# A change to a kernel

A Trainium2 kernel in raw Bass. Each change is traced through the code before it is run; then its result is given, and at the end why.

## The inputs

From the reference program:

~~~python
D_MODEL = 1024
BATCH = 1
SEQ = 1024
DEPTH = 1
DEC_BATCH = 1
DEC_SEQ = 1024
PAST_LEN = 128
GRID_W = 64
D_ATTN = D_MODEL // 2
HEAD_DIM = 64
N_Q_HEADS = D_ATTN // HEAD_DIM
N_KV_HEADS = 2
Q_PER_KV = N_Q_HEADS // N_KV_HEADS
KV_WIDTH = N_KV_HEADS * HEAD_DIM
Q_BLOCK = 128
ROPE_THETA = 10000.0
ROPE_SECTION = HEAD_DIM // 2
QK_EPS = 1e-6
D_LRU = D_MODEL - D_ATTN
N_LRU_HEADS = 8
LRU_HEAD_DIM = D_LRU // N_LRU_HEADS
CONV_WIDTH = 4
CONV_LEFT = CONV_WIDTH // 2
LRU_C = 8.0
D_MIX = D_ATTN + D_LRU
D_IN_PROJ = D_ATTN + 2 * KV_WIDTH + 2 * D_LRU
N_GROUPS = 4
EXPERTS_PER_GROUP = 4
N_EXPERTS = N_GROUPS * EXPERTS_PER_GROUP
TOP_K = 2
D_EXPERT = 256
LN_EPS = 1e-5
DEEPNORM_ALPHA = (2.0 * DEPTH) ** 0.25
DEEPNORM_BETA = (8.0 * DEPTH) ** -0.25
kernel_name = 'hymba_rglru_axial_gqa_hmoe_encoder'
~~~

The reference program's inputs, by name, type and shape:

~~~text
x_prompt: float32 [1, 1024, 1024]
x_sample: float32 [1, 1024, 1024]
ln_in_g: float32 [1024]
ln_in_b: float32 [1024]
w_in: float32 [1, 1024, 1792]
conv_w: float32 [1, 4, 512]
conv_b: float32 [1, 512]
lru_wa: float32 [1, 2, 8, 64, 64]
lru_ba: float32 [1, 2, 8, 64]
lru_wx: float32 [1, 2, 8, 64, 64]
lru_bx: float32 [1, 2, 8, 64]
lru_lambda: float32 [1, 2, 512]
q_norm_g: float32 [1, 64]
k_norm_g: float32 [1, 64]
attn_out_g: float32 [1, 512]
lru_out_g: float32 [1, 512]
w_out: float32 [1, 1024, 1024]
ln1_g: float32 [1, 1024]
ln1_b: float32 [1, 1024]
router_wg: float32 [1, 1024, 4]
router_bg: float32 [1, 4]
router_we: float32 [1, 1024, 4, 4]
router_be: float32 [1, 4, 4]
exp_w1: float32 [1, 16, 1024, 256]
exp_w3: float32 [1, 16, 1024, 256]
exp_w2: float32 [1, 16, 256, 1024]
ln2_g: float32 [1, 1024]
ln2_b: float32 [1, 1024]
~~~

## The kernel

This version passes the check below. Parts that the changes do not touch are left out, as marked.

~~~python
from contextlib import ExitStack, contextmanager
import concourse.bass as bass
from concourse import mybir
F32 = mybir.dt.float32
BF16 = mybir.dt.bfloat16
F32R = mybir.dt.float32r
I32 = mybir.dt.int32
U32 = mybir.dt.uint32
ALU = mybir.AluOpType
ACT = mybir.ActivationFunctionType
AX = mybir.AxisListType.X
P = 128
D = 1024
KD = D // P
SEQS = 2
SEQ = 1024
T = SEQS * SEQ
# ... lines 18 to 22 left out
HD = 64
NQ = 8
NKV = 2
# ... lines 26 to 37 left out
DE = 256
KE = DE // P
RW = G + NE
MT = 2 * NT + NE
# ... lines 42 to 50 left out
    def __init__(self, eng, sem, done=0):
        self.eng, self.sem, self.done, self.n = eng, sem, done, 0
# ... lines 53 to 56 left out
def rsqrt(dve, link, x, y, t, wide=False):
# ... lines 58 to 73 left out
def build(nc, x, ln_in_g, ln_in_b, w_in, conv_w, conv_b, lru_wa, lru_ba, lru_wx, lru_bx, lru_lambda,
# ... lines 75 to 80 left out
    h1_dram = nc.dram_tensor("h1_dram", (T + P, D), F32, kind="Internal").ap()
    sum_dram = nc.dram_tensor("sum_dram", (T + P, D), F32, kind="Internal").ap()
# ... lines 83 to 85 left out
    with ExitStack() as whole:
        sb = lambda n, s, d=F32: whole.enter_context(nc.sbuf_tensor(n, s, d))
        ident = sb("ident", [P, P])
        identr = sb("identr", [P, P], F32R)
        logits = sb("logits", [P, NT, RW])
        with ExitStack() as kept:
# ... lines 92 to 96 left out
            sem = kept.enter_context(semaphores(nc, "k_"))
# ... lines 98 to 115 left out
            attend(nc, w_out, attn_out_g, lru_out_g, ln1_g, ln1_b, router_wg, router_bg, router_we,
                   router_be, ident, k_hi, k_lo, v_all, lru_dram, lru_sums, h_dram, q_dram, h1_dram, sum_dram,
                   logits, wq_hi[:].rearrange("p k n -> p (k n)")[:, 0:NQ * P].rearrange("p (h t) -> p h t", h=NQ), q_in)
        sb = lambda n, s, d=F32: whole.enter_context(nc.sbuf_tensor(n, s, d))
        lists = sb("lists", [P, MT + 3], U32)
        gates = sb("gates", [P, MT])
        tile_expert = sb("tile_expert", [P, MT], I32)
        split_at = sb("split_at", [P, MT], I32)
        pair_live = sb("pair_live", [P, MT // 2], I32)
        last_tile = sb("last_tile", [P, 1], I32)
        tables = (lists, tile_expert, split_at, pair_live, last_tile)
        with ExitStack() as kept:
            sb = lambda n, s, d=F32: kept.enter_context(nc.sbuf_tensor(n, s, d))
            up_w = [sb(n, [P, 2, KD, 2 * DE], d) for n, d in (("up_raw", F32), ("up_hi", F32R), ("up_lo", F32R))]
            down_w = [sb(n, [P, 2, KE, D], d) for n, d in (("down_raw", F32), ("down_hi", F32R), ("down_lo", F32R))]
            route(nc, ident, logits, gates, *tables, exp_w1, exp_w3, exp_w2, up_w, down_w)
            with semaphores(nc, "s_") as sem:
# ... lines 133 to 141 stand in the diff
    def sem(name):
        held.append(nc.alloc_semaphore(prefix + name))
        return held[-1]
    yield sem
    nc.clear_and_free_semaphores(held)
    nc.all_engine_barrier()
def row(ap, n):
    return ap.rearrange("(o n) -> o n", o=1).broadcast_to([P, n])
def project_xy(nc, x, ln_g, ln_b, w_in, ident, identr, xc_dram, y_dram, k_hi, k_lo, v_all, wq_raw, wq_hi, raw, wq_lo,
               spare, h_dram, ht_hi_dram, ht_lo_dram, lru_vectors, lru_rows, quarter_decay, nhalf_decay):
    with ExitStack() as ctx:
        sb = lambda n, s, d=F32: ctx.enter_context(nc.sbuf_tensor(n, s, d))
        ps = lambda n, s, d=F32: ctx.enter_context(nc.psum_tensor(n, s, d))
        sem = ctx.enter_context(semaphores(nc, "a_"))
        NF = 2 * FT
        NB = 4
        BW = NF * P // NB
# ... lines 159 to 161 left out
        g_b = sb("ln_in_g_b", [P, D])
        b_b = sb("ln_in_b_b", [P, D])
# ... lines 164 to 189 left out
        x_in = [sem(f"x_tile_loaded{j}") for j in range(2)]
# ... lines 191 to 215 left out
        block = ctx.enter_context(nc.Block())
        @block.sync
        def _(sp):
            w_rows = w_in[0].rearrange("(k p) n -> p k n", p=P)[:, :, QKVW:QKVW + NF * P]
            def load_tile(t):
                sp.dma_start(xt[t % 2], x[t * P:(t + 1) * P, :]).then_inc(x_in[t % 2], 16)
            for t in range(2):
                load_tile(t)
            for b in range(NB):
                if b == 0:
                    sp.dma_start(g_b[:], row(ln_g, D)).then_inc(ln_sem, 16)
                    sp.dma_start(b_b[:], row(ln_b, D)).then_inc(ln_sem, 16)
# ... lines 228 to 243 left out
        def _(pool):
            pool.memset(ident[:], 0.0).then_inc(id_sem, 1)
# ... lines 246 to 248 left out
            for t in range(2, NT):
                pool.wait_ge(hg_done, t + 1)
                pool.tensor_tensor(ht[t % 2], ht[t % 2], b_b[:], ALU.add).then_inc(h_done, 1)
        @block.tensor
        def _(pe):
# ... lines 254 to 262 left out
            def project(c, f):
# ... lines 264 to 270 left out
                cols = slice(f * P, (f + 1) * P)
# ... lines 272 to 282 left out
        def _(act):
            def split(b):
                cols = slice(b * BW, (b + 1) * BW)
                act.wait_ge(w_in_sem[b], 16)
                act.activation(w_hi[:, :, cols], raw[:, :, cols], ACT.Copy).then_inc(hi_made, 1)
            def normalise(c):
                act.wait_ge(stats_done, c)
                for j in range(2):
                    act.activation(xt[j], xt[j], ACT.Identity, bias=shift[:, j:j + 1], scale=rstd[:, j:j + 1])\
                       .then_inc(xn_done, 1)
            def turn(c):
                u = c % 2
                for j in range(2):
# ... lines 296 to 300 left out
                    act.activation(t_hi[u][:, j], tps[j][:], ACT.Copy).then_inc(hi_done, 1)
# ... lines 302 to 311 left out
            def evict(c, f):
                n = NF * c + f
                if f < FT:
# ... lines 315 to 317 left out
                    act.activation(xw[:, f, HALO:HALO + CH], acc[f % ACCS][:, 0:CH], ACT.Copy).then_inc(acc_free, 1)
# ... lines 319 to 354 left out
            for c in range(NC):
                for f in range(NF):
# ... lines 357 to 371 left out
                    if c == NC - 1 and f < FT:
                        for k in (2 * f, 2 * f + 1):
# ... lines 374 to 377 left out
                            act.activation(wq_hi[:, k, :], wq_raw[:, k, :], ACT.Copy).then_inc(wq_made, 1)
# ... lines 379 to 388 left out
        def _(dve):
            link = Chain(dve, dve_link)
            dve.wait_ge(id_sem, 2)
            dve.tensor_copy(identr[:], ident[:]).then_inc(id_sem, 1)
            def split(f):
                cols = slice(f * P, (f + 1) * P)
# ... lines 395 to 397 left out
            def norms(c):
                for j in range(2):
                    dve.wait_ge(x_in[j], 16 * c + 16)
# ... lines 401 to 413 left out
            def whole_norm():
                dve.wait_ge(ln_sem, 32)
                for t in range(2):
                    dve.scalar_tensor_tensor(ht[t], xt[t], mv[:, t, 0:1], g_b[:], ALU.subtract, ALU.mult).then_inc(hg_done, 1)
                    dve.wait_ge(hg_done, t + 1)
                    dve.scalar_tensor_tensor(ht[t], ht[t], rstd[:, t:t + 1], b_b[:], ALU.mult, ALU.add).then_inc(h_done, 1)
            def gain(c):
                for j in range(2):
# ... lines 422 to 425 left out
                    dve.tensor_tensor(ht[j], xt[j], g_b[:], ALU.mult).then_inc(hg_done, 1)
            def turn(c, j):
# ... lines 428 to 511 left out
        for n, src in enumerate((lru_ba, lru_bx)):
# ... lines 513 to 515 left out
def qkv_lru(nc, raw, w_hi, w_lo, spare, q_g, k_g, rope, identr, ht_hi_dram, ht_lo_dram, k_hi, k_lo, v_all, q_dram,
            lru_wa, lru_wx, xc_dram, y_dram, lru_dram, gb, quarter_decay, nhalf_decay, lru_sums, q_in):
    with ExitStack() as ctx:
        sb = lambda n, s, d=F32: ctx.enter_context(nc.sbuf_tensor(n, s, d))
        ps = lambda n, s, d=F32: ctx.enter_context(nc.psum_tensor(n, s, d))
        sem = ctx.enter_context(semaphores(nc, "b_"))
# ... lines 522 to 524 left out
        TILES = [NT - 1, NT - 2] + list(range(NT - 2))
# ... lines 526 to 529 left out
        g_b = sb("qk_g_b", [P, 2, HD])
# ... lines 531 to 553 left out
        ones = sb("ones_b", [P, 2])
# ... lines 555 to 564 left out
        rows_in = sem("qk_rows_loaded")
        tab_in = sem("rope_loaded")
        c_in = [sem(f"tile_loaded{u}") for u in range(2)]
        tables = sem("rope_tables_made")
# ... lines 569 to 585 left out
        x_in = [sem(f"lru_x_loaded{j}") for j in range(2)]
# ... lines 587 to 598 left out
        ones_made = sem("ones_made_b")
        squared = sem("lru_squared")
        last_sums = sem("last_sums_done")
        block = ctx.enter_context(nc.Block())
# ... lines 603 to 605 left out
        def _(sp):
            def load_c(t):
# ... lines 608 to 610 left out
                for dst, src in ((c_hi, ht_hi_dram), (c_lo, ht_lo_dram)):
                    sp.dma_start(dst[u][:].rearrange("p k t -> p (k t)").bitcast(F32), src[TILES[t]]).then_inc(c_in[u], 16)
# ... lines 613 to 615 left out
            def load_x(n):
# ... lines 617 to 619 left out
                sp.dma_start(xc[n % 2][:], unit(xc_dram, n)).then_inc(x_in[n % 2], 16)
# ... lines 621 to 629 left out
            sp.dma_start(g_b[:, 0, :], row(q_g[0], HD)).then_inc(rows_in, 16)
            sp.dma_start(g_b[:, 1, :], row(k_g[0], HD)).then_inc(rows_in, 16)
# ... lines 632 to 658 left out
        def _(pe):
            def sums(n, out):
                pe.wait_ge(ones_made, 1)
# ... lines 662 to 679 left out
            def back(t, uses):
                u = t % 2
                pe.wait_ge(lo_done, t + 1)
                for use in (3 * t + part for part in uses):
                    if use >= 2:
                        pe.wait_ge(tr_free, use - 1)
                    for j in range(4):
                        if use < 3 * t + 2:
                            src = q_st[u][:, 4 * (use - 3 * t) + j]
                        else:
                            src = k_st[u][:, j // NKV, j % NKV]
                        last = pe.transpose(tr[use % 2][:, j, :], src.rearrange("p c d -> p (c d)"), identr[:])
                    last.then_inc(tr_done, 1)
            def gates(n, pair):
                s, f = UNITS[n]
                pe.wait_ge(x_in[n % 2], 16 * (n // 2) + 16)
# ... lines 696 to 718 left out
        def _(act):
# ... lines 720 to 724 left out
            def square(t, unit=None):
# ... lines 726 to 733 left out
                act.activation(xr[u], pj[u][:, 0:QKW], ACT.Copy).then_inc(copied, 1)
# ... lines 735 to 737 left out
            def split(t):
# ... lines 739 to 742 left out
                rows = by_head(rt[u])
# ... lines 744 to 753 left out
            def evict_k(t):
# ... lines 755 to 758 left out
                cols = slice(TILES[t] * P, (TILES[t] + 1) * P)
# ... lines 760 to 905 left out
        def _(pool):
# ... lines 907 to 935 left out
            def split(t):
                u = t % 2
                rows = by_head(rt[u])
# ... lines 939 to 951 left out
def attend(nc, w_out, attn_g, lru_g, ln_g, ln_b, router_wg, router_bg, router_we, router_be, ident,
           k_hi, k_lo, v_all, lru_dram, lru_sums, h_dram, q_dram, h1_dram, sum_dram, logits, first_q, q_in):
    with ExitStack() as ctx:
        sb = lambda n, s, d=F32: ctx.enter_context(nc.sbuf_tensor("d_" + n, s, d))
        ps = lambda n, s, d=F32: ctx.enter_context(nc.psum_tensor("d_" + n, s, d))
        sem = ctx.enter_context(semaphores(nc, "d_"))
# ... lines 958 to 962 left out
        g_b = sb("ln1_g_b", [P, D])
        b_b = sb("ln1_b_b", [P, D])
# ... lines 965 to 971 left out
        ones = sb("ones", [P, 2])
# ... lines 973 to 1004 left out
        rows_in = sem("rows_loaded_d")
        out_g_in = sem("out_g_loaded")
        raw_in = [sem(f"wo_raw_loaded{j}") for j in range(2)]
        ones_made = sem("ones_made")
# ... lines 1009 to 1047 left out
        block = ctx.enter_context(nc.Block())
# ... lines 1049 to 1120 left out
        def _(pe):
# ... lines 1122 to 1165 left out
            def project_to(out, first_k, half):
                for k in range(FT):
                    kk = first_k + k
                    cols = slice(half * 512, (half + 1) * 512)
# ... lines 1170 to 1178 left out
            def turn(src, first_k):
                turn_to(m_ps, src, first_k).then_inc(m_done, 1)
# ... lines 1181 to 1184 left out
            def aux(t, u, h, post, late):
# ... lines 1186 to 1191 left out
                if not has:
                    pe.sem_inc(m_done, 1)
                    pe.sem_inc(m_free, 1)
# ... lines 1195 to 1214 left out
                if h == 7:
                    pe.wait_ge(rows_in, 96)
# ... lines 1217 to 1226 left out
            project_to(s_ps[0][:, 512:D], FT, 1).then_inc(lru_proj, 1)
# ... lines 1228 to 1232 left out
            for n, src in enumerate((h1, s_t[1])):
                for half in range(2):
# ... lines 1235 to 1239 left out
                    turn_to(flat[half], src, half * FT).then_inc(turned, 1)
# ... lines 1241 to 1245 left out
        def _(act):
            act.sem_inc(xn_done, 1)
            act.activation(vs[:, :, :, 0], v_all[:].rearrange("p t (g d) -> p t g d", g=NKV), ACT.Copy).then_inc(vh_made, 1)
# ... lines 1249 to 1254 left out
            def read_o(t, i):
                act.wait_ge(ot_done, PAIRS * t + i + 1)
                need(act, back_done, PAIRS * t + i)
                act.activation(ot[:], ot_ps[:, 0:2 * P], ACT.Copy).then_inc(ots_done, 1)
            def head(t, u, s, h, nxt, post, beside):
# ... lines 1260 to 1265 left out
                for c in range(2):
                    act.wait_ge(tr_done[c], n + 1)
                    act.activation(pt_hi[:, c * HALF:(c + 1) * HALF, h % 2], pt_ps[c][:], ACT.Copy).then_inc(pth_done[c], 1)
                if nxt[0]:
                    exp(*nxt[0])
                if not post:
                    act.wait_ge(raw_in[h % 2], 16 * (h // 2 + 1))
                    act.wait_ge(out_g_in, 32)
                    act.activation(w_hi[:, h, :], raw[h % 2][:], ACT.Copy, scale=out_g[:, h:h + 1]).then_inc(hi_made, 1)
                beside()
            def aux(t, u, h, post, late):
# ... lines 1277 to 1284 left out
                if h in (3, 5) and late:
                    part = slice(0, FT) if h == 3 else slice(FT, KD)
                    act.wait_ge(m_done, NQ * t + h + 1)
                    act.activation(h1t[:, part], m_ps[:].rearrange("p (k t) -> p k t", k=FT), ACT.Copy).then_inc(m_free, 1)
                if h == 7:
                    act.wait_ge(y_in, 16 * t + 16)
                    act.wait_ge(m_done, NQ * t + 7)
                    act.activation(m_hi[:, FT:KD], yt[:], ACT.Copy).then_inc(yh_done, 1)
# ... lines 1293 to 1295 left out
            act.activation(m_hi[:, 0:FT], m_ps[:].rearrange("p (k t) -> p k t", k=FT), ACT.Copy).then_inc(mh_done, 1)
# ... lines 1297 to 1299 left out
            for n in range(2):
                if n:
                    act.wait_ge(routed, 1)
                for half in range(2):
                    act.wait_ge(turned, 2 * n + half + 1)
                    out = m_ps[:].rearrange("p (k t) -> p k t", k=FT) if half == 0 else pt_ps[0][:]
                    act.activation(h1t[:, half * FT:(half + 1) * FT], out, ACT.Copy).then_inc(h1t_read, 1)
        @block.vector
        def _(dve):
            dve.memset(ones[:], 1.0).then_inc(ones_made, 1)
            dve.memset(var[:], 1.0).then_inc(ones_made, 1)
            dve.tensor_tensor(fold[:], ident[:, 0:HD], ident[:, HD:2 * HD], ALU.add).then_inc(ones_made, 1)
            dve.wait_ge(ones_made, 3)
# ... lines 1313 to 1463 left out
        def _(pool):
            def affine(t, u):
# ... lines 1466 to 1468 left out
                for half in range(2):
                    part = slice(half * 512, (half + 1) * 512)
                    pool.tensor_tensor(h1[:, part], s_t[u][:, part], g_b[:, part], ALU.mult).then_inc(hg_done, 1)
                    pool.wait_ge(hg_done, 2 * t + half + 3)
                    pool.tensor_tensor(h1[:, part], h1[:, part], b_b[:, part], ALU.add).then_inc(h1_done, 1)
            pool.sem_inc(hg_done, 2)
            pool.wait_ge(rows_in, 96)
# ... lines 1476 to 1479 left out
def load_expert(sp, exp_w1, exp_w3, exp_w2, up_raw, down_raw, e, b, loaded):
    part = lambda w: w[0][bass.ds(e, 1)].rearrange("o (k p) n -> p (o k) n", p=P)
    sp.dma_start(up_raw[:, b, :, 0:DE], part(exp_w1)).then_inc(loaded, 16)
    sp.dma_start(up_raw[:, b, :, DE:2 * DE], part(exp_w3)).then_inc(loaded, 16)
    sp.dma_start(down_raw[:, b], part(exp_w2)).then_inc(loaded, 16)
def route(nc, ident, logits, gates, lists, tile_expert, split_at, pair_live, last_tile,
          exp_w1, exp_w3, exp_w2, up_w, down_w):
    with ExitStack() as ctx:
        sb = lambda n, s, d=F32: ctx.enter_context(nc.sbuf_tensor("r_" + n, s, d))
        sem = ctx.enter_context(semaphores(nc, "r_"))
# ... lines 1490 to 1512 left out
        ones = sb("ones", [P, P], BF16)
# ... lines 1514 to 1568 left out
        counted = sem("counted")
        vals_done = sem("token_values_done")
        pairs_hot = sem("pairs_hot")
        spread = sem("numbers_spread")
# ... lines 1573 to 1576 left out
        block = ctx.enter_context(nc.Block())
        @block.gpsimd
        def _(pool):
# ... lines 1580 to 1582 left out
            pool.memset(ones[:], 1.0).then_inc(made, 1)
# ... lines 1584 to 1610 left out
        def _(act):
# ... lines 1612 to 1614 left out
            act.activation(lanes[:], lane_f[:].unsqueeze(2).broadcast_to([P, P, PAIRS]), ACT.Copy).then_inc(spread, 1)
            act.wait_ge(gap_done, 1)
            act.activation(x2[:], gap[:], ACT.Exp).then_inc(x2_done, 1)
            act.activation(tiles[:], tile_f[:].unsqueeze(2).broadcast_to([P, MT, PAIRS]), ACT.Copy).then_inc(spread, 1)
            act.wait_ge(w_in[0], 48)
            for w in (up_w, down_w):
                act.activation(w[1][:, 0], w[0][:, 0], ACT.Copy).then_inc(hi_made, 1)
            act.wait_ge(hi_made, 2)
        @block.vector
        def _(dve):
# ... lines 1625 to 1686 left out
            dve.wait_ge(spread, 2)
# ... lines 1688 to 1717 left out
            link(dve.tensor_copy(lists[:, 0:MT], found[:]))
            link(dve.tensor_copy(gates[:], list_ps[:, 4]))
            link(dve.tensor_tensor(gates[:], gates[:], list_ps[:, 3], ALU.add))
            link(dve.tensor_tensor(gates[:], gates[:], list_ps[:, 2], ALU.add))
        @block.tensor
        def _(pe):
# ... lines 1724 to 1727 left out
            pe.matmul(tot_ps[:].rearrange("p (e t) -> p e t", e=NE), ones[:], m, start=True, stop=True).then_inc(counted, 1)
            pe.wait_ge(zeroed, 1)
            for n in range(KEPT_BUSY):
                pe.matmul(busy_ps[:], ones[:], busy[:], start=True, stop=True)
            for n in range(PAIRS):
# ... lines 1733 to 1744 stand in the diff
        UP_POOL = 3
        DOWN_POOL = 1
        up_raw, up_hi, up_lo = up_w
        down_raw, down_hi, down_lo = down_w
        ix = [sb(f"ix{u}", [P, 1], U32) for u in range(2)]
        xg = [sb(f"xg{u}", [P, D]) for u in range(2)]
# ... lines 1751 to 1758 left out
        yt = [sb(f"yt{u}", [P, D]) for u in range(2)]
# ... lines 1760 to 1765 left out
        x_in = [sem(f"rows_gathered{u}") for u in range(2)]
# ... lines 1767 to 1776 left out
        xl_done = [sem(f"xt_lo_done{c}") for c in range(2)]
# ... lines 1778 to 1780 left out
        h_done = sem("hid_transposed")
        hh_done = sem("ht_hi_done")
        hl_done = sem("ht_lo_done")
        y_done = [sem(f"y_done{c}") for c in range(2)]
# ... lines 1785 to 1791 stand in the diff
            return eng.value_load(tile_expert[0:1, bass.ds(j, 1)], min_val=0, max_val=NE - 1)
        def beside_first_tile(eng, j, split):
            flag = eng.value_load(split_at[0:1, bass.ds(j, 1)], min_val=0, max_val=1)
            with eng.If(flag > 0):
                split(eng.value_load(tile_expert[0:1, bass.ds(j, 1)], min_val=0, max_val=NE - 2) + 1)
# ... lines 1797 to 1799 left out
        def make_up_lo(eng, e, i, made):
            rows = slice(i * (KD // UP_PARTS), (i + 1) * (KD // UP_PARTS))
            eng.wait_ge(up_hi_made, UP_PARTS * e + i + 1)
            eng.nop(nofuse=True)
            eng.tensor_tensor(buffer(up_lo, e, rows), buffer(up_raw, e, rows), buffer(up_hi, e, rows).bitcast(F32),
                              ALU.subtract).then_inc(made, 1)
        def make_down_lo(eng, e, k, made):
            row_k = slice(k, k + 1)
# ... lines 1808 to 1811 left out
        def run_tiles(eng, begin, ahead, split_first, up, turn, down, turn_hid, split_rest, last_down=None):
            def tile(j, u, is_first=False):
                begin(j, u)
                if split_first:
                    beside_first_tile(eng, j, split_first)
                up(j, u)
                turn(j + 1, 1 - u)
                ahead(j + 3, 1 - u)
                if not is_first:
                    down(j - 1, 1 - u)
                turn_hid(j, u)
                if split_rest:
                    beside_first_tile(eng, j, split_rest)
            last = eng.value_load(last_tile[0:1, 0:1], min_val=1, max_val=MT - 1)
            last_expert = expert_of(eng, last) if last_down else None
            turn(0, 0)
            ahead(2, 0)
            tile(0, 0, is_first=True)
            tile(1, 1)
            def pair(n, then=None):
                flag = eng.value_load(pair_live[0:1, bass.ds(n, 1)], min_val=0, max_val=1)
                with eng.If(flag > 0):
                    for u in range(2):
                        tile(2 * n + u, u)
                    if then:
                        then()
            pair(1)
            with eng.Fori(1, MT // 4) as n:
                pair(2 * n, lambda: pair(2 * n + 1))
            if last_down:
                last_down(last, 1, last_expert)
            else:
                down(last, 1)
            return last
        def skip(j, u):
            pass
        @block.sync
        def _(sp):
            for b in range(2):
                sp.sem_inc(w_in[b], 48)
            with sp.Fori(0, NE // 2 - 1) as n:
                for b in range(2):
                    sp.wait_ge(w_in[b], 48 * n + 48)
                    sp.sem_inc(w_ready, 1)
                    for made, parts in lo_parts:
                        sp.wait_ge(made, parts * (2 * n + b + 1))
                        sp.nop(nofuse=True)
                    load_expert(sp, exp_w1, exp_w3, exp_w2, up_raw, down_raw, 2 * n + 2 + b, b, w_in[b])
            for b in range(2):
                sp.wait_ge(w_in[b], 48 * (NE // 2))
                sp.sem_inc(w_ready, 1)
            last = sp.value_load(last_tile[0:1, 0:1], min_val=1, max_val=MT - 1)
            sp.wait_ge(y_added, 16 * last + 16)
            sp.nop(nofuse=True)
            for t in range(EARLY):
                sp.dma_start(first_rows[t], sum_dram[t * P:(t + 1) * P, :]).then_inc(rows_in[t], 16)
        @block.gpsimd
        def _(pool):
            def ahead(j, u):
                pool.wait_ge(ix_done, j + 1)
                pool.nop(nofuse=True)
                pool.indirect_dma_start(xg[u][:], None, h1_dram, bass.IndirectOffsetOnAxis(ix[u][:, 0:1], 0))\
                    .then_inc(x_in[u], 16)
# ... lines 1875 to 1877 left out
            def down(j, u):
                pool.wait_ge(gate_done, j + 1)
                pool.nop(nofuse=True)
                pool.wait_ge(yt_done[0], j + 2)
                pool.nop(nofuse=True)
                pool.wait_ge(yt_done[1], j + 2)
                pool.nop(nofuse=True)
                need(pool, y_added, 16 * j)
                pool.nop(nofuse=True)
                pool.indirect_dma_start(sum_dram, bass.IndirectOffsetOnAxis(sx[u][:, 0:1], 0), yt[u][:], None,
# ... lines 1888 to 1891 left out
            last = run_tiles(pool, skip, ahead, None, skip, skip, down, skip, split_rest)
            pool.wait_ge(y_added, 16 * last + 16)
            pool.nop(nofuse=True)
            pool.wait_ge(x_in[1], 8 * last + 24)
            pool.nop(nofuse=True)
            pool.wait_ge(x_in[0], 8 * last + 40)
            pool.nop(nofuse=True)
        @block.tensor
        def _(pe):
            def turn(j, u):
                pe.wait_ge(x_in[u], 8 * (j - u) + 16)
                for c in range(2):
                    pe.wait_ge(xl_done[c], j + 1)
                    for i in range(HALF):
                        k = c * HALF + i
                        last = pe.transpose(t_ps[c][:, i, :], xg[u][:, k * P:(k + 1) * P], ident[:])
                    last.then_inc(t_done[c], 1)
            def up(j, u):
# ... lines 1910 to 1912 left out
                for k in range(KD):
                    if k % HALF == 0:
                        pe.wait_ge(xl_done[k // HALF], j + 2)
                    w = [buffer(part, e, slice(k, k + 1)).rearrange("p o n -> p (o n)") for part in (up_hi, up_lo)]
                    last = three_pass(pe, a_ps[:], (xt_hi[u][:, k, :], xt_lo[u][:, k, :]), w, k == 0, k == KD - 1)
                last.then_inc(a_done, 1)
            def turn_hid(j, u):
                pe.wait_ge(hid_done, j + 2)
                pe.wait_ge(hl_done, j + 1)
                for k in range(KE):
                    last = pe.transpose(h_ps[:, k, :], hid[:, k * P:(k + 1) * P], ident[:])
                last.then_inc(h_done, 1)
            def down(j, u):
                down_with(j, u, expert_of(pe, j))
            def down_with(j, u, e):
# ... lines 1928 to 1930 left out
                for c in range(2):
                    pe.wait_ge(yt_done[c], j + 1)
                    for k in range(KE):
                        w = [buffer(part, e, slice(k, k + 1)).rearrange("p o n -> p (o n)")[:, c * 512:(c + 1) * 512]
                             for part in (down_hi, down_lo)]
                        last = three_pass(pe, y_ps[c][:], (ht_hi[:, k, :], ht_lo[:, k, :]), w, k == 0, k == KE - 1)
                    last.then_inc(y_done[c], 1)
            run_tiles(pe, skip, skip, None, up, turn, down, turn_hid, None, down_with)
        @block.scalar
        def _(act):
            act.sem_inc(go, 1)
            act.sem_inc(up_hi_made, UP_PARTS)
            act.sem_inc(down_hi_made, DOWN_PARTS)
            for c in range(2):
                act.sem_inc(yt_done[c], 1)
            def split_up(e, parts):
                for i in parts:
                    rows = slice(i * (KD // UP_PARTS), (i + 1) * (KD // UP_PARTS))
                    act.wait_ge(go, 1)
                    act.activation(buffer(up_hi, e, rows), buffer(up_raw, e, rows), ACT.Copy).then_inc(up_hi_made, 1)
# ... lines 1951 to 1953 left out
            def split_rest(e):
                for k in range(DOWN_PARTS):
                    act.wait_ge(go, 1)
                    act.activation(buffer(down_hi, e, slice(k, k + 1)), buffer(down_raw, e, slice(k, k + 1)), ACT.Copy)\
# ... lines 1958 to 1961 left out
            def up(j, u):
# ... lines 1963 to 1965 left out
            def turn(j, u):
                for c in range(2):
                    act.wait_ge(t_done[c], j + 1)
                    act.activation(xt_hi[u][:, c * HALF:(c + 1) * HALF], t_ps[c][:], ACT.Copy).then_inc(xh_done[c], 1)
            def down(j, u):
                act.wait_ge(gate_done, j + 1)
                for c in range(2):
                    act.wait_ge(y_done[c], j + 1)
                    act.activation(yt[u][:, c * 512:(c + 1) * 512], y_ps[c][:], ACT.Copy, scale=gate[u][:, 0:1])\
                       .then_inc(yt_done[c], 1)
            def turn_hid(j, u):
                act.wait_ge(h_done, j + 1)
                act.activation(ht_hi[:], h_ps[:], ACT.Copy).then_inc(hh_done, 1)
            run_tiles(act, begin, skip, split_first, up, turn, down, turn_hid, split_rest)
        @block.vector
        def _(dve):
            dve.sem_inc(a_done, 1)
            dve.sem_inc(hid_done, 1)
            dve.sem_inc(hl_done, 1)
            for c in range(2):
                dve.sem_inc(xl_done[c], 1)
            def index(j, u):
                dve.nop(nofuse=True)
                dve.tensor_copy(ix[u][:], lists[:, bass.ds(j, 1)]).then_inc(ix_done, 1)
# ... lines 1990 to 2000 left out
            def up(j, u):
                dve.wait_ge(sg_done, j + 1)
                dve.tensor_tensor(hid[:], sg[:], a_ps[:, DE:2 * DE], ALU.mult).then_inc(hid_done, 1)
            def turn(j, u):
                for c in range(2):
                    part = slice(c * HALF, (c + 1) * HALF)
                    dve.wait_ge(xh_done[c], j + 1)
                    dve.tensor_tensor(xt_lo[u][:, part], t_ps[c][:], xt_hi[u][:, part].bitcast(F32), ALU.subtract)\
                       .then_inc(xl_done[c], 1)
            def turn_hid(j, u):
                dve.wait_ge(hh_done, j + 1)
                dve.tensor_tensor(ht_lo[:], h_ps[:], ht_hi[:].bitcast(F32), ALU.subtract).then_inc(hl_done, 1)
                need(dve, y_added, 16 * (j - 1))
                dve.nop(nofuse=True)
                dve.tensor_copy(gate[u][:], gates[:, bass.ds(j, 1)])
                dve.nop(nofuse=True)
                dve.tensor_copy(sx[u][:], lists[:, bass.ds(j, 1)]).then_inc(gate_done, 1)
            index(0, 0)
            index(1, 1)
# ... lines 2020 to 2026 stand in the diff
        SIZES = (2, 2, 4, 4, 2, 2)
        GT = max(SIZES)
        FIRSTS = [sum(SIZES[:g]) for g in range(len(SIZES))]
        NG = len(SIZES)
        POOL_GAIN = (0, 1, 2)
        DVE_ALL = (7, 11, 14, 15)
        ACT_SUMS = (4, 5)
        ON_ACT = [t for t in range(NT) if t not in DVE_ALL]
        SHARED = [t for t in ON_ACT if t not in POOL_GAIN]
        STORES = (0, 1, 2, 3, 4, 7, 5, 6, 8, 11, 9, 10, 12, 14, 13, 15)
        rows = [sb(n, [1, D]) for n in ("g_row", "b_row")]
        ones = sb("ones", [1, P])
        eps = sb("eps", [P, 1])
        warm = sb("warm", [P, 1])
        g_b = sb("g_b", [P, D])
        b_b = sb("b_b", [P, D])
        x = first_rows + [sb(f"x{t}", [P, D])[:] for t in range(len(first_rows), NT)]
        stats = [sb(f"stats{j}", [P, GT, 12]) for j in range(2)]
        root = [sb(f"root{j}", [P, GT]) for j in range(2)]
        small = [ctx.enter_context(nc.psum_tensor(f"c_small{j}", [P, 8, GT], F32)) for j in range(2)]
        mv = [s[:, 0:2, :].rearrange("p m n -> p (m n)").rearrange("p (n m) -> p n m", m=2) for s in small]
        nhalf, tmp = [[s[:, m, :] for s in small] for m in (2, 3)]
        guess = sb("guess", [P, GT])
        rstd = [sb(f"rstd{g}", [P, GT]) for g in range(NG)]
        shift = [sb(f"shift{g}", [P, GT]) for g in range(NG)]
        less_mean = [sb(f"less_mean{g}", [P, GT]) for g in range(NG)]
        total = [sb(f"total{g}", [P, GT]) for g in range(NG)]
        spread_sum = [sb(f"spread_sum{g}", [P, GT]) for g in range(NG)]
        junk = sb("junk", [P, D])
        wide = [ctx.enter_context(nc.psum_tensor("c_" + n, [P, D], F32)) for n in ("g_wide", "b_wide")]
        rows_in = sem("rows_loaded")
        consts = sem("constants_made")
        spread = sem("rows_spread")
        kept_done = sem("rows_in_sbuf")
        pool_gain = sem("pool_gain_done")
        dve_link = sem("dve_link")
        mv_done = sem("mean_var_done")
        root_done = sem("root_done")
        ln_done = sem("stats_done")
        xn_done = sem("normalised")
        xg_done = sem("gain_done")
        o_done = sem("out_done")
        own_gain = sem("dve_gain_done")
        total_done = sem("total_done")
        mean_done = sem("less_mean_done")
# ... lines 2072 to 2078 stand in the diff
                sp.dma_start(x[t], sum_dram[t * P:(t + 1) * P, :]).then_inc(x_in[t], 16)
            for t in STORES:
                if t in DVE_ALL:
                    sp.wait_ge(own_done, DVE_ALL.index(t) + 1)
                else:
                    sp.wait_ge(o_done, ON_ACT.index(t) + 1)
                sp.dma_start(out[t * P:(t + 1) * P, :], x[t]).then_inc(stored, 16)
            sp.wait_ge(stored, 16 * NT)
        @block.tensor
        def _(pe):
            pe.wait_ge(consts, 2)
            pe.wait_ge(rows_in, 32)
            for n in range(2):
                for half in range(2):
                    cols = slice(512 * half, 512 * half + 512)
                    pe.matmul(wide[n][:, cols], ones[:], rows[n][:, cols], start=True, stop=True).then_inc(spread, 1)
        @block.vector
        def _(dve):
            link = Chain(dve, dve_link)
            def moments(g):
                j = g % 2
                for i in range(SIZES[g]):
                    t = FIRSTS[g] + i
                    dve.wait_ge(x_in[t], 16)
# ... lines 2103 to 2108 left out
            def norm(g):
# ... lines 2110 to 2130 left out
            def gain(g):
                for t in range(FIRSTS[g], FIRSTS[g] + SIZES[g]):
                    if t in SHARED:
                        dve.wait_ge(spread, 2)
                        dve.wait_ge(xn_done, ON_ACT.index(t) + 1)
                        dve.tensor_tensor(x[t], x[t], wide[0][:], ALU.mult).then_inc(xg_done, 1)
            def whole(g):
                for t in range(FIRSTS[g], FIRSTS[g] + SIZES[g]):
                    if t in DVE_ALL:
                        n, i = DVE_ALL.index(t), t - FIRSTS[g]
                        dve.wait_ge(spread, 4)
                        dve.wait_ge(ln_done, g + 1)
                        dve.scalar_tensor_tensor(x[t], x[t], less_mean[g][:, i:i + 1], wide[0][:], ALU.add, ALU.mult)\
                           .then_inc(own_gain, 1)
                        dve.wait_ge(own_gain, n + 1)
                        dve.scalar_tensor_tensor(x[t], x[t], rstd[g][:, i:i + 1], wide[1][:], ALU.mult, ALU.add)\
                           .then_inc(own_done, 1)
            dve.memset(ones[:], 1.0).then_inc(consts, 1)
            dve.memset(eps[:], LN_EPS / ALPHA ** 2).then_inc(consts, 1)
            moments(0)
            moments(1)
            norm(0)
            norm(1)
            for g in range(NG):
                gain(g)
                if g + 2 < NG and g + 2 not in ACT_SUMS:
                    moments(g + 2)
                whole(g)
                if g + 2 < NG:
                    norm(g + 2)
        @block.scalar
        def _(act):
            act.dma_start(rows[0][:], ln_g.rearrange("(o n) -> o n", o=1)).then_inc(rows_in, 16)
            act.dma_start(rows[1][:], ln_b.rearrange("(o n) -> o n", o=1)).then_inc(rows_in, 16)
            def take_root(g):
                j, n = g % 2, SIZES[g]
                if g >= 2:
                    act.wait_ge(ln_done, g - 1)
                if g in ACT_SUMS:
                    act.wait_ge(sums_done, FIRSTS[g] - FIRSTS[ACT_SUMS[0]] + n)
                    act.activation(root[j][:, 0:n], spread_sum[g][:, 0:n], ACT.Sqrt, bias=eps[:], scale=1.0 / D)\
# ... lines 2172 to 2175 left out
            def sums(t):
                g = ACT_SUMS[0] if t < FIRSTS[ACT_SUMS[1]] else ACT_SUMS[1]
                n, i = t - FIRSTS[ACT_SUMS[0]], t - FIRSTS[g]
                act.wait_ge(x_in[t], 16)
                if n:
                    act.wait_ge(sums_done, n)
                act.activation(junk[:], x[t], ACT.Copy, accum_out=total[g][:, i:i + 1]).then_inc(total_done, 1)
                act.wait_ge(total_done, n + 1)
                act.activation(less_mean[g][:, i:i + 1], total[g][:, i:i + 1], ACT.Copy, scale=-1.0 / D).then_inc(mean_done, 1)
# ... lines 2185 to 2187 left out
            def normalise(g):
                act.wait_ge(ln_done, g + 1)
                for i in range(SIZES[g]):
                    t = FIRSTS[g] + i
                    if t in DVE_ALL:
                        continue
                    act.activation(x[t], x[t], ACT.Identity, bias=shift[g][:, i:i + 1], scale=rstd[g][:, i:i + 1])\
                       .then_inc(xn_done, 1)
            act.wait_ge(consts, 2)
            act.activation(warm[:], eps[:], ACT.Sqrt)
            take_root(0)
            take_root(1)
            for n, kept in enumerate((g_b, b_b)):
                for half in range(2):
                    cols = slice(512 * half, 512 * half + 512)
                    act.wait_ge(spread, 2 * n + half + 1)
                    act.activation(kept[:, cols], wide[n][:, cols], ACT.Copy).then_inc(kept_done, 1)
                if n == 0:
                    normalise(0)
            normalise(1)
            take_root(2)
            sums(12)
            normalise(2)
            take_root(3)
            sums(13)
            sums(14)
            normalise(3)
            take_root(4)
            sums(15)
            normalise(4)
            take_root(5)
            normalise(5)
        @block.gpsimd
        def _(pool):
            for t in ON_ACT:
                if t in POOL_GAIN:
                    pool.wait_ge(kept_done, 2)
                    pool.wait_ge(xn_done, ON_ACT.index(t) + 1)
                    pool.tensor_tensor(x[t], x[t], g_b[:], ALU.mult).then_inc(pool_gain, 1)
                    pool.wait_ge(pool_gain, POOL_GAIN.index(t) + 1)
                    pool.wait_ge(kept_done, 4)
                else:
                    pool.wait_ge(xg_done, SHARED.index(t) + 1)
                pool.tensor_tensor(x[t], x[t], b_b[:], ALU.add).then_inc(o_done, 1)
# ... lines 2232 to 2236 left out
    grid_w, theta, half = 64, 10000.0, HD // 4
# ... lines 2238 to 2262 left out
~~~

## The check

Each version is built for the chip and then run in the instruction-level simulator with its race detector on. The run must end, and the outputs must be finite and agree with the reference within bounds. A version can fail by a data race, a semaphore race, a deadlock, NaN or inf, wrong values, a read of memory that it has not written, or a refusal by the build. The simulator fills memory that was never written with NaN and refuses most reads of bytes that still belong to an earlier tile.

## Change 1, to the kernel above

~~~diff
--- before.py
+++ after.py
@@ -133,9 +133,10 @@
                 rows_in = [sem(f"sum_rows_loaded{t}") for t in range(NT)]
                 first_rows = [up_w[0][:, b, 2 * k:2 * k + 2, :].rearrange("p k n -> p (k n)")
                               for b in range(2) for k in range(KD // 2)]
-                experts(nc, exp_w1, exp_w3, exp_w2, up_w, down_w, ident, gates, *tables, h1_dram, sum_dram,
-                        first_rows, rows_in)
-                combine(nc, ln2_g[0], ln2_b[0], sum_dram, out, first_rows, rows_in)
+                with semaphores(nc, "e_") as sem, nc.Block() as block:
+                    experts(nc, sem, block, exp_w1, exp_w3, exp_w2, up_w, down_w, ident, gates, *tables, h1_dram, sum_dram,
+                            first_rows, rows_in)
+                    combine(nc, block, ln2_g[0], ln2_b[0], sum_dram, out, first_rows, rows_in)
 @contextmanager
 def semaphores(nc, prefix):
     held = []
@@ -1733,12 +1734,11 @@
                 pe.wait_ge(pairs_hot, (n * PARTS // PAIRS + 1) * (1 + VALS))
                 last = pe.matmul(list_ps[:], hot_lane[:, :, n], val_tile[:, :, :, n], start=n == 0, stop=n == PAIRS - 1)
             last.then_inc(listed, 1)
-def experts(nc, exp_w1, exp_w3, exp_w2, up_w, down_w, ident, gates, lists, tile_expert, split_at, pair_live, last_tile,
+def experts(nc, sem, block, exp_w1, exp_w3, exp_w2, up_w, down_w, ident, gates, lists, tile_expert, split_at, pair_live, last_tile,
             h1_dram, sum_dram, first_rows, rows_in):
     with ExitStack() as ctx:
         sb = lambda n, s, d=F32: ctx.enter_context(nc.sbuf_tensor("e_" + n, s, d))
         ps = lambda n, s, d=F32: ctx.enter_context(nc.psum_tensor("e_" + n, s, d))
-        sem = ctx.enter_context(semaphores(nc, "e_"))
         HALF = KD // 2
         UP_PARTS = 4
         DOWN_PARTS = KE
@@ -1785,7 +1785,6 @@
         yt_done = [sem(f"yt_done{c}") for c in range(2)]
         gate_done = sem("gate_ready")
         y_added = sem("y_added")
-        block = ctx.enter_context(nc.Block())
         def buffer(w, e, rows):
             return w[:, bass.ds(e % 2, 1), rows, :].rearrange("p o k n -> p (o k) n")
         def expert_of(eng, j):
@@ -2020,7 +2019,7 @@
             split_first(0)
             split_rest(0)
             run_tiles(dve, skip, ahead, split_first, up, turn, skip, turn_hid, split_rest)
-def combine(nc, ln_g, ln_b, sum_dram, out, first_rows, x_in):
+def combine(nc, block, ln_g, ln_b, sum_dram, out, first_rows, x_in):
     with ExitStack() as ctx:
         sb = lambda n, s, d=F32: ctx.enter_context(nc.sbuf_tensor("c_" + n, s, d))
         sem = ctx.enter_context(semaphores(nc, "c_"))
@@ -2072,7 +2071,6 @@
         sums_done = sem("sums_done")
         own_done = sem("dve_out_done")
         stored = sem("stored")
-        block = ctx.enter_context(nc.Block())
         @block.sync
         def _(sp):
             for t in range(EARLY, NT):
~~~

### Trace

1. The diff, hunk by hunk.
 - Hunk 1: the caller opens semaphores "e_" and one `nc.Block()` around both `experts` and `combine`.
 - Hunks 2 and 3: `experts` takes `sem` and `block` as arguments. It no longer opens its own semaphore set or block, but keeps its `ExitStack` with the "e_" SBUF and PSUM tensors.
 - Hunk 4: `combine` takes `block`. It keeps its own `ExitStack` with the "c_" tensors and "c_" semaphores.
 - Hunk 5: `combine` no longer opens its own block.
 - No compute instruction, shape or index changes.

2. Names. In `experts`, `sem(f"rows_gathered{u}")` now resolves to the parameter, which is the function yielded by `semaphores(nc, "e_")`. In the caller, `rows_in` is built with the outer "s_" function before the inner `as sem` rebinds the name. `combine` still gets `sem` from its own "c_" set. All names resolve.

3. What the removed boundary carried. Before, `experts` closed its stack in reverse order. The block ended first, then `nc.clear_and_free_semaphores(held)` and `nc.all_engine_barrier()` ran, then the "e_" tensors were released. `combine` therefore allocated its tensors and started after an all-engine barrier. Now `experts` returns with only the tensor releases done. The barrier of the "e_" set comes after `combine`. Between the last expert instruction and the first combine instruction of an engine, only that engine's own queue remains, plus whatever waits the code states.

4. Do the "c_" tensors take the bytes of the "e_" tensors? The `with ExitStack() as ctx` of `experts` ends before `combine` is called, so its `sbuf_tensor` contexts are deallocated. In `experts` the first printed SBUF allocations are `ix0`, `ix1` ([P, 1] U32), then `xg0`, `xg1` ([P, D], 4096 bytes each). In `combine` the first are `rows[0]` and `rows[1]` ([1, D], 4096 bytes each), then `ones`, `eps`, `warm`, `g_b`, `b_b`. Both stacks start on the same outer level, with the up and down weights held beneath. So `rows[0]` begins where `ix0` began, and on partition 0 covers `ix0`, `ix1` and nearly all of `xg0`. `rows[1]` covers the end of `xg0` and nearly all of `xg1`.

5. Who writes `rows[0]`, and after what? The ACT body of `combine` opens with `act.dma_start(rows[0][:], ...)`, with no wait before it. In front of it on the ACT queue stands the end of `run_tiles(act, ...)`: `down(last, 1)`, which waits for `gate_done >= last + 1` and `y_done[c] >= last + 1`, then issues two activations into `yt[1]`.

6. Who still writes `xg[0]`? Take last = 5.
 - Pool in `tile(j, u)` runs `ahead(j + 3, 1 - u)`. The first trips are `ahead(2, 0)`, then tile 0 gives `ahead(3, 1)`, and tile 1 gives `ahead(4, 0)`.
 - Tile 5, with u = 1, gives `ahead(8, 0)`: an indirect gather into `xg[0]` that raises `x_in[0]` by 16.
 - The even gathers are tiles 0, 2, 4, 6 and 8, five of them, so `x_in[0]` ends at 80. The formula `8 * last + 40` gives 80, so the final Pool wait is exactly for that gather.

7. Does anything carry the completion of gather 8 to ACT? PE reads `xg[0]` last in `turn(6, 0)`, which waits for `x_in[0] >= 8 * 6 + 16 = 64`, meaning gathers 0, 2, 4 and 6. No printed PE, ACT or DVE instruction waits for 80. The one wait that does is Pool's `pool.wait_ge(x_in[0], 8 * last + 40)`, which increments nothing that ACT waits on. `y_done` comes from PE, and `gate_done` from DVE after `need(dve, y_added, 16 * (j - 1))`. Neither says that gather 8 landed.

8. Could the scatters order it? Pool issues gather 8 before the scatters of tiles 4 and 5. The Trainium skill's DMA page says that two DMAs through the same engine are not ordered, and that only the full semaphore count shows data has landed. What reaches ACT behind `gate_done` is only `y_added >= 16 * (5 - 1)`, the scatters of tiles 0 to 3, all issued before gather 8, so it says nothing about gather 8. The load into `rows[0]` is a separate ACT-issued DMA, which that page likewise leaves unordered against Pool's. Both write partition 0 of the same bytes. If the gather lands later, `ln_g` is overwritten by token data too. For `rows[1]` and gather 7 into `xg[1]`, `x_in[1] >= 8 * last + 24 = 64` is its completion, while PE's last wait on `x_in[1]` is in `turn(5, 1)`, at 8 * 4 + 16 = 48.

9. Reads of `ix`. Gather 8 reads `ix[0]` through `IndirectOffsetOnAxis(ix[u][:, 0:1], 0)`, and `rows[0]` covers those 4 bytes on partition 0. If the ACT load lands before that read, the index is a gain's bit pattern. The conflict is again unordered.

10. DVE. Its combine body starts with `dve.memset(ones[:], 1.0)`, also without a wait. `ones` lies 8192 bytes from the region's start, and `xg1` ends at least 8 bytes past that because of the two `ix` tensors. So the memset touches the tail of `xg1` or its neighbour. That is a second overlap, dependent on padding.

11. SP. It waits for `y_added >= 16 * last + 16` before the early loads, so `sum_dram` is complete when `combine` loads `x[t]`. `first_rows` lives in `up_raw`, whose allocation outlives both functions. The DRAM side is closed by that wait. It does not reach ACT or DVE before their first writes to reused SBUF.

12. PSUM. `wide` and `small` take banks freed by `experts`. PE waits for `consts` and `rows_in` before writing `wide`. `consts` comes from DVE after its last expert work, and `rows_in` comes from loads that ACT issues after its own, though ACT's last activations are followed on its queue only by DMA issues. Which banks coincide depends on omitted allocations, so this is left open.

13. Semaphore clearing. `combine` now leaves its stack with the block still open, so the clear of the "c_" set and its barrier are emitted inside the block rather than behind its end. Where the builder puts those instructions is not printed. A clear meeting SP's `stored` wait, or a refusal over a second `@block.sync` on one block, is possible but cannot be settled here. A misplaced clear at the end would be met after the overlap of step 8.

14. Weighing. The surest fault is the missing barrier between releasing `ix`/`xg` and reusing them as `rows`. On every schedule, the ACT load has no ordering edge from the trailing gather into `xg[0]`, and the detector should report this near the start of the combine part. Semaphore clearing comes later, and a builder refusal rests on unseen behaviour. The forecast is a data race in SBUF.

Verdict before the run: it fails with a data race (chance of passing: 4 in 100).

### Result

The version failed with a data race.

~~~text
RaceCondition: Single-core race (core 0)
WRITE(c_g_row) without proper synchronization with prior op READ(e_ix0) that updates e_rows_gathered0 to 368, but this WRITE only waited on e_rows_gathered0 >= 352 since its last clear or decrement (160 increments before that are not counted). The current op is SDMA packets on HWDGE queue of Activation (qActDynamicHW) engines 0 (#64 on engine 0).
Prior Instruction I-11911 :  PL DMACopy out=[dt.float32@e_xg0_set:[[1024, 128], [1, 1024]]] in=[dt.float32@h1_dram_set:[[1024, 2176], [1, 1024]], dt.uint32@e_ix0_set:[[1, 128], [1, 1]], R[Pool_last_index_11909]] queue=qPoolDynamic mode=Copy oob_is_err=True cce_op=AluOpType.bypass single_packet=False ant_dge_precooked=False  update:S[e_rows_gathered0]+=16
Current Instruction I-16534 : ACT DMACopy out=[dt.float32@c_g_row_set:[[1024, 1], [1, 1024]]] in=[dt.float32@in_ln2_g_set:[[1024, 1], [1, 1024]]] queue=qActDynamicHW mode=Copy oob_is_err=True cce_op=AluOpType.bypass single_packet=False ant_dge_precooked=True  update:S[c_rows_loaded]+=16
~~~

## Trying a fix

Steps 7 to 9 found it. c_g_row is rows[0] over e_ix0. The prior gather raises e_rows_gathered0 to 368, 8 * last + 40 with last = 41, while ACT inherits only 352 from PE's turn(42, 0). Pool alone waits for 368; ACT, which loads c_g_row, needs that knowledge.

~~~diff
--- before.py
+++ after.py
@@ -134,8 +134,9 @@
                 first_rows = [up_w[0][:, b, 2 * k:2 * k + 2, :].rearrange("p k n -> p (k n)")
                               for b in range(2) for k in range(KD // 2)]
-                with semaphores(nc, "e_") as sem, nc.Block() as block:
+                with semaphores(nc, "e_") as sem, semaphores(nc, "c_") as c_sem, nc.Block() as block:
+                    drained = sem("experts_drained")
                     experts(nc, sem, block, exp_w1, exp_w3, exp_w2, up_w, down_w, ident, gates, *tables, h1_dram, sum_dram,
-                            first_rows, rows_in)
-                    combine(nc, block, ln2_g[0], ln2_b[0], sum_dram, out, first_rows, rows_in)
+                            first_rows, rows_in, drained)
+                    combine(nc, c_sem, block, ln2_g[0], ln2_b[0], sum_dram, out, first_rows, rows_in, drained)
 @contextmanager
 def semaphores(nc, prefix):
@@ -1736,5 +1737,5 @@
             last.then_inc(listed, 1)
 def experts(nc, sem, block, exp_w1, exp_w3, exp_w2, up_w, down_w, ident, gates, lists, tile_expert, split_at, pair_live, last_tile,
-            h1_dram, sum_dram, first_rows, rows_in):
+            h1_dram, sum_dram, first_rows, rows_in, drained):
     with ExitStack() as ctx:
         sb = lambda n, s, d=F32: ctx.enter_context(nc.sbuf_tensor("e_" + n, s, d))
@@ -1896,4 +1897,5 @@
             pool.wait_ge(x_in[0], 8 * last + 40)
             pool.nop(nofuse=True)
+            pool.sem_inc(drained, 1)
         @block.tensor
         def _(pe):
@@ -2020,8 +2022,7 @@
             split_rest(0)
             run_tiles(dve, skip, ahead, split_first, up, turn, skip, turn_hid, split_rest)
-def combine(nc, block, ln_g, ln_b, sum_dram, out, first_rows, x_in):
+def combine(nc, sem, block, ln_g, ln_b, sum_dram, out, first_rows, x_in, drained):
     with ExitStack() as ctx:
         sb = lambda n, s, d=F32: ctx.enter_context(nc.sbuf_tensor("c_" + n, s, d))
-        sem = ctx.enter_context(semaphores(nc, "c_"))
         SIZES = (2, 2, 4, 4, 2, 2)
         GT = max(SIZES)
@@ -2074,4 +2075,5 @@
         @block.sync
         def _(sp):
+            sp.wait_ge(drained, 1)
             for t in range(EARLY, NT):
                 sp.dma_start(x[t], sum_dram[t * P:(t + 1) * P, :]).then_inc(x_in[t], 16)
@@ -2144,4 +2146,5 @@
                         dve.scalar_tensor_tensor(x[t], x[t], rstd[g][:, i:i + 1], wide[1][:], ALU.mult, ALU.add)\
                            .then_inc(own_done, 1)
+            dve.wait_ge(drained, 1)
             dve.memset(ones[:], 1.0).then_inc(consts, 1)
             dve.memset(eps[:], LN_EPS / ALPHA ** 2).then_inc(consts, 1)
@@ -2159,4 +2162,5 @@
         @block.scalar
         def _(act):
+            act.wait_ge(drained, 1)
             act.dma_start(rows[0][:], ln_g.rearrange("(o n) -> o n", o=1)).then_inc(rows_in, 16)
             act.dma_start(rows[1][:], ln_b.rearrange("(o n) -> o n", o=1)).then_inc(rows_in, 16)
~~~

Pool raises drained after both gather totals and the last scatter, which itself follows gate_done and yt_done, hence PE's y_done. ACT, DVE and SP wait before touching reused bytes; PE follows through consts. Moving the c_ set outside the block puts its clear behind the block's end. One semaphore is added. The remaining risks are left-out expert instructions beyond these counts and how two bodies per engine end in one block. Chance of passing: 77 in 100.

The patched version passed the check.

The run confirms that the version with `drained` passes this check; it was not run on a chip. The patch cures the fault: ACT, DVE and SP now wait behind Pool's gather counts. It gives up the start of their reusing work before Pool has drained, while the shared block stays. Since `run_tiles` returns `last`, ACT and DVE could wait on the gather counts themselves, but no run tried that, and those counts do not cover the last scatter. No run tested the SP and DVE waits or the moved "c_" set alone.

## Why change 1 failed

The deciding rule is in the code, where freed bytes need a wait before another engine reuses them, and on the DMA page of the Trainium skill: only the full semaphore count shows that data landed. Before the change, the block end, the semaphore clear and `nc.all_engine_barrier()` carried Pool's last waits to every engine. A chip is exposed too: an early load can corrupt the index, and a late gather can overwrite the gain row.

The trace in hindsight. The forecast of the trace was right. Step 3 has the order of the old exit wrong: `experts` entered the "e_" semaphores before its tensors, so the tensors were released after the block ended and before the clear and the barrier. The barrier still stood before `combine`, so the forecast does not change. Steps 6 and 7 decided it: the trailing gather has a completion count that only Pool awaits, and their formula holds for the real `last` as well. Step 9 names the exact pair reported; step 14 put the write of `xg[0]` first, which belongs to the same gather. The overlap assumed in step 4 from allocation order is confirmed for `e_ix0` and `c_g_row`. The reuse by `ones` in step 10 is ordered by DVE's wait in the patched version, and the "c_" clear of step 13 now stands behind the block's end; no run shows either as a failure. Which PSUM banks coincide, the doubt of step 12, rests on left-out lines and stays open, though the patched version passed.

To carry over. When two phases are merged into one block, list each allocation freed between them and find, for every access to it that may still be in flight, prefetches issued past the last use included, which engine waits for its completion (for a DMA, its full count) and whether that wait reaches each engine that reuses the bytes.
